# A change to a kernel

A Trainium2 kernel in Tile. Each change is traced through the code before it is run; then its result is given, and at the end why.

## The inputs

From the reference program:

~~~python
D_MODEL = 2048
BATCH = 1
SEQ = 512
DEPTH = 2
N_MIXERS = 2
N_ATTN_LAYERS = (DEPTH + 1) // 2
N_RWKV_LAYERS = DEPTH // 2
N_VRES_LAYERS = max(N_RWKV_LAYERS - 1, 0)
DA_HEAD_DIM = 128
DA_VALUE_DIM = 2 * DA_HEAD_DIM
DA_HEADS = D_MODEL // DA_VALUE_DIM
DA_WIDTH = DA_HEADS * DA_VALUE_DIM
DA_IN_COLS = 4 * DA_WIDTH
ROPE_THETA = 10000.0
Q_BLOCK = 128
RW_HEAD_DIM = 64
RW_HEADS = D_MODEL // RW_HEAD_DIM
RW_WIDTH = RW_HEADS * RW_HEAD_DIM
DECAY_RANK = max(32, int(round(1.8 * D_MODEL ** 0.5 / 32)) * 32)
ICLR_RANK = max(32, int(round(1.8 * D_MODEL ** 0.5 / 32)) * 32)
VRES_RANK = max(32, int(round(1.3 * D_MODEL ** 0.5 / 32)) * 32)
RW_IN_COLS = 4 * RW_WIDTH + DECAY_RANK + ICLR_RANK
RW_SPLITS = [RW_WIDTH, 2 * RW_WIDTH, 3 * RW_WIDTH, 4 * RW_WIDTH, 4 * RW_WIDTH + DECAY_RANK]
GN_EPS = 64e-5
NORM_EPS = 1e-6
kernel_name = "hybrid_diffattn_rwkv7_interleaved"
F32 = jnp.float32
~~~

The reference program's inputs, by name, type and shape:

~~~text
x: float32 [1, 512, 2048]
positions: int32 [1, 512]
norm_w: float32 [2, 2048]
da_w_in: float32 [1, 2048, 8192]
da_q_gain: float32 [1, 128]
da_k_gain: float32 [1, 128]
da_lam_q1: float32 [1, 128]
da_lam_k1: float32 [1, 128]
da_lam_q2: float32 [1, 128]
da_lam_k2: float32 [1, 128]
da_subln_w: float32 [1, 256]
da_w_out: float32 [1, 2048, 2048]
rw_w_in: float32 [1, 2048, 8384]
rw_mu: float32 [1, 8384]
rw_w0: float32 [1, 2048]
rw_decay_up: float32 [1, 96, 2048]
rw_a0: float32 [1, 2048]
rw_iclr_up: float32 [1, 96, 2048]
rw_k_k: float32 [1, 2048]
rw_k_a: float32 [1, 2048]
rw_r_k: float32 [1, 32, 64]
rw_gn_w: float32 [1, 2048]
rw_gn_b: float32 [1, 2048]
rw_w_out: float32 [1, 2048, 2048]
rw_vres_down: float32 [0, 2048, 64]
rw_vres_mu: float32 [0, 64]
rw_v0: float32 [0, 2048]
rw_vres_up: float32 [0, 64, 2048]
~~~

## The kernel

This version passes the check below. Parts that the changes do not touch are left out, as marked.

~~~python
import math
from contextlib import ExitStack
import numpy as np
import concourse.bacc as _bacc
import concourse.bass as bass
import concourse.tile as tile
from concourse import mybir
from concourse._compat import with_exitstack
from concourse.bass_utils import run_bass_kernel_spmd
from concourse.masks import make_identity
F32 = mybir.dt.float32
F32R = mybir.dt.float32r
# ... lines 13 to 19 left out
P = 128
# ... lines 21 to 23 left out
NT = T // P
NH = 8
# ... lines 26 to 45 left out
    y = sh[:].bitcast(F32)
    for i in range(3):
        nc.vector.tensor_mul(t[:], y, y)
        nc.vector.scalar_tensor_tensor(t[:], t[:], -0.5, v, ALU.mult, ALU.mult)
        o = out if i == 2 else y
        nc.vector.scalar_tensor_tensor(o, t[:], 1.5, y, ALU.add, ALU.mult)
def load_w(g, raw, block, k0, ks, queue=None):
    with g.tc.issue_after(g.last) if g.last and not queue else ExitStack():
        ld = (queue or g.nc.sync).dma_start(out=raw[:, ks, :], in_=block[:, k0 + ks.start : k0 + ks.stop, :])
    g.last = ld.ins if g.last and not queue else g.last
    return ld.ins
class Halves:
    def __init__(self, parts, n):
        self.parts, self.n = parts, n
    def __getitem__(self, at):
        return self.parts[at[1] // self.n][at[0], at[1] % self.n, at[2]]
@urgent
def split_w(g, block, kg, cols, k0, raw=None):
    nc = g.nc
    held = raw is not None and block is not None
    if raw is None:
        raw = g.wraw.tile([P, kg, cols], F32, name="wraw", tag="wraw")
        load_w(g, raw, block, k0, slice(0, kg))
    n = kg // 2
    his, los = [], []
    for k in range(0, kg, n):
        hi = g.wh.tile([P, n, cols], F32R, name="wh", tag="wh")
        lo = g.wl.tile([P, n, cols], F32R, name="wl", tag="wl")
        with ExitStack() as after:
            if held and k0 + k < 4:
                for ins in g.made[k0 + k - 1] if k0 + k else [g.made_prm]:
                    after.enter_context(g.tc.issue_after(ins))
            nc.scalar.copy(hi[:], raw[:, k : k + n])
            g.split = nc.vector.tensor_sub(lo[:], raw[:, k : k + n], hi[:].bitcast(F32)).ins
        his.append(hi)
        los.append(lo)
    return Halves(his, n), Halves(los, n)
def mm3(nc, out, aH, aL, bH, bL, start, stop, g=None, skip=False):
    for a, b, s, e in ((aH, bH, start, False), (aH, bL, False, False), (aL, bH, False, stop)):
        m = nc.tensor.matmul(out, a, b, start=s, stop=e, skip_group_check=skip)
        if g:
# ... lines 87 to 94 stand in the diff
            self.wait = next(self.steps, None)
        if g.state and g.later:
            with g.tc.issue_after(g.state.ins):
                g.later.pop(0)()
        g.state = None
        if self.wait is None:
            g.chains.remove(self)
    def finish(self, g):
        while self.wait is not None:
            with g.tc.issue_after(g.m.ins):
                self.step(g)
class Solve:
    def __init__(self, g, steps):
        self.steps = steps
        g.solve = self
        self.step(g)
    def step(self, g, m=None):
        g.at = m
        with g.tc.high_priority(offset=SOLVE):
            self.wait = next(self.steps, None)
        if self.wait is None:
            g.solve = None
    def finish(self, g):
        while self.wait is not None:
# ... lines 119 to 124 stand in the diff
            g.solve.step(g, m)
# ... lines 126 to 132 stand in the diff
    nc = g.nc
    pts = [g.pp.tile([P, 512], F32, name="pp", tag="pp") if t < npp else
           g.ps.tile([P, 512], F32, name="pt", tag="pb", bufs=2) for t in range(NT)]
    KG = 1024 // cols
    m = None
    for k0 in range(0, KT, KG):
        raw, fine = g.first.pop(0) if g.first else (None, False)
        if fine:
            more(1, None)
        wh, wl = split_w(g, block, KG, cols, k0, raw)
        slow = more and late and k0 + KG == KT
        by_k = fine or slow or 0 < k0 < KT - KG
        order = [(k, t) for k in range(KG) for t in range(NT)] if by_k else \
                [(k, t) for t in range(NT) for k in range(KG)]
        for i, (k, t) in enumerate(order):
            if more and (fine and i % 2 == 0 or i in (0, 2, 4)):
                more(1 + i // 2 if fine else k0 + (k + 1 + i % 4 // 2 if slow else KG + i // 2), m)
            kk = k0 + k
            s = slice(t * P, (t + 1) * P)
            m = mm3(nc, pts[t][:, :cols], aH[kk][:, s], aL[kk][:, s], wh[:, k, :], wl[:, k, :],
                    kk == 0, kk == KT - 1, g)
    return pts
def fetch_rows(g, pieces, queue, tag="junk", bufs=2):
    t = g.tmpc.tile([P, P], F32, name="prow", tag=tag, bufs=bufs)
    for r0, n, ap in pieces:
        queue.dma_start(out=t[r0 : r0 + n, :], in_=ap)
    return t
def load_rows(g, pieces, rows, queue=None, t=None, o=None):
    nc = g.nc
    t = t or fetch_rows(g, pieces, queue)
    ps = g.ps.tile([P, 512], F32, name="prp", tag="pa", bufs=2)
    nc.tensor.transpose(ps[:, :rows], t[:rows, :], g.ident[:rows, :rows])
    o = o or g.const.tile([P, rows], F32, name=f"prm{pieces[0][2].tensor.name}")
    g.made_prm = nc.vector.tensor_copy(o[:], ps[:, :rows]).ins
    return o
def rope_tables(g, aps):
    nc = g.nc
    c, tmp = g.lc, g.tmpc
    pos_i = tmp.tile([P, NT], I32, name="pos_i")
    nc.sync.dma_start(out=pos_i[:], in_=aps["positions"].rearrange("o (t p) -> (o p) t", p=P),)
    pos = tmp.tile([P, NT], F32, name="pos")
# ... lines 174 to 180 left out
    MAGIC = 12582912.0
    nc.vector.tensor_scalar(n[:], ang[:], 1.0 / (2 * math.pi), MAGIC, ALU.mult, ALU.add)
    nc.vector.tensor_scalar(n[:], n[:], MAGIC, None, ALU.subtract)
    rest = 2 * math.pi
    for bits in (4, 12, 20, None):
        part = rest if bits is None else math.floor(rest * 2 ** (bits - 2)) / 2 ** (bits - 2)
        rest -= part
        nc.vector.scalar_tensor_tensor(ang[:], n[:], -part, ang[:], ALU.mult, ALU.add)
    nc.vector.tensor_scalar(ang[:], ang[:], math.pi, -math.pi, ALU.min, ALU.max)
    sn = tmp.tile([P, NT, 64], F32, name="sn")
    cs = tmp.tile([P, NT, 64], F32, name="cs")
    nc.scalar.activation(sn[:], ang[:], AF.Sin)
    nc.scalar.activation(cs[:], ang[:], AF.Sin, scale=0.5)
    nc.vector.tensor_mul(cs[:], cs[:], cs[:])
    nc.vector.tensor_scalar(cs[:], cs[:], -2.0, 1.0, ALU.mult, ALU.add)
    g.C = c.tile([P, NT, 2, P], F32, name="ropeC")
    g.S = c.tile([P, NT, 2, P], F32, name="ropeS")
    for i, nm in enumerate(("da_q_gain", "da_k_gain")):
        gn = tmp.tile([P, P], F32, name="gain" + nm)
        nc.sync.dma_start(out=gn[:], in_=aps[nm][0].partition_broadcast(P))
        for t in range(NT):
            nc.vector.tensor_mul(g.C[:, t, i, 0:64], cs[:, t, :], gn[:, 0:64])
            nc.vector.tensor_mul(g.C[:, t, i, 64:128], cs[:, t, :], gn[:, 64:128])
            nc.vector.scalar_tensor_tensor(g.S[:, t, i, 0:64], sn[:, t, :], -1.0, gn[:, 64:128],
                                           ALU.mult, ALU.mult)
            nc.vector.tensor_mul(g.S[:, t, i, 64:128], sn[:, t, :], gn[:, 0:64])
def lambda_full(g, aps):
    nc = g.nc
    e = []
    for i in (1, 2):
        a = g.tmpc.tile([P, P], F32, name=f"lq{i}")
        b = g.tmpc.tile([P, P], F32, name=f"lk{i}")
        nc.sync.dma_start(out=a[:], in_=aps[f"da_lam_q{i}"][0].partition_broadcast(P))
        nc.sync.dma_start(out=b[:], in_=aps[f"da_lam_k{i}"][0].partition_broadcast(P))
        nc.vector.tensor_mul(a[:], a[:], b[:])
        s = g.tmpc.tile([P, 1], F32, name=f"ls{i}")
        nc.vector.reduce_sum(s[:], a[:], AX.X)
        nc.scalar.activation(s[:], s[:], AF.Exp)
        e.append(s)
    g.neglam = g.const.tile([P, 1], F32, name="neglam")
# ... lines 221 to 228 stand in the diff
def rope(g, q, t):
    nc, t1 = g.nc, q.t1s[t]
    t2 = g.work.tile([P, 512], F32, name="t2", tag="p1", bufs=1)
    for c in range(4):
        cs = slice(c * P, (c + 1) * P)
        nc.scalar.activation(t2[:, cs], t1[:, cs], AF.Square, scale=g.rstd0[:, t : t + 1],
                             accum_out=q.ss[:, t, c : c + 1])
    t1v = t1[:].rearrange("p (a b c) -> p a b c", a=2, b=2)
    t2v = t2[:].rearrange("p (a b c) -> p a b c", a=2, b=2)
    def tab(x, lo, hi):
        return x[:, t, :, None, lo:hi].to_broadcast([P, 2, 2, hi - lo])
    nc.vector.tensor_mul(t2v[:, :, :, 0:64], t1v[:, :, :, 64:128], tab(g.S, 0, 64))
    nc.vector.tensor_mul(t2v[:, :, :, 64:128], t1v[:, :, :, 0:64], tab(g.S, 64, 128))
    nc.vector.tensor_mul(t1v, t1v, tab(g.C, 0, P))
    nc.vector.tensor_add(t1[:], t1[:], t2[:])
def norm_qk(g, q):
    nc, ss, rr = g.nc, q.ss, q.rr
    nc.vector.tensor_scalar(ss[:], ss[:], 1.0 / P, EPS, ALU.mult, ALU.add)
    rsqrt(g, rr[:].rearrange("p t c -> p (t c)"), ss[:].rearrange("p t c -> p (t c)"), 4 * NT, "r16")
    nc.vector.tensor_mul(rr[:], rr[:], g.rstd0[:, :, None].to_broadcast([P, NT, 4]))
    nc.vector.tensor_scalar(q.sq[:], rr[:, :, 0:2], P ** -0.5, None, ALU.mult)
    for t in range(NT):
        for c in (2, 3):
            cs = slice(c * P, (c + 1) * P)
            nc.scalar.activation(q.t1s[t][:, cs], q.t1s[t][:, cs], AF.Copy, scale=rr[:, t, c : c + 1])
def head_qk(g, qk):
    q = QK(g)
    for t in range(NT):
        with g.tc.high_priority(offset=AHEAD):
            g.nc.scalar.copy(q.t1s[t][:], qk[t][:])
    for t in range(NT):
        rope(g, q, t)
    norm_qk(g, q)
    return q
def head_qkT(g):
    w = g.work
    return (w.tile([P, 4, T], F32R, name="qkT", tag="qkT", bufs=1),
            w.tile([P, 4, T], F32R, name="qkL", tag="qkL", bufs=1))
def keys(g, q, qkT, gap):
    for t in range(NT):
        turn_qk(g, q.t1s, *qkT, t)
        yield gap
def turn_qk(g, t1s, qkT, qkL, t):
    nc = g.nc
    pt = g.ps.tile([P, 512], F32, name="pt", tag="pb")
    for c in range(4):
        nc.tensor.transpose(pt[:, c * P : (c + 1) * P], t1s[t][:, c * P : (c + 1) * P], g.ident[:])
    ts = slice(t * P, (t + 1) * P)
    pv = pt[:].rearrange("p (c q) -> p c q", c=4)
    nc.scalar.copy(qkT[:, :, ts], pv)
    nc.vector.tensor_sub(qkL[:, :, ts], pv, qkT[:, :, ts].bitcast(F32))
class VG:
    def __init__(self, g):
        self.V = g.work.tile([P, NT, 256], F32R, name="V", tag="V", bufs=1)
        self.VL = g.work.tile([P, NT, 256], F32R, name="VL", tag="VL", bufs=1)
        self.G = g.work.tile([P, NT, 256], F32, name="G", tag="G", bufs=1)
    def convert(self, g, t, vg):
        nc, w, V, VL, G = g.nc, g.work, self.V, self.VL, self.G
# ... lines 287 to 292 left out
def attention(g, h, qkT, qkL, sq, vg, gap, rows=None, yT=None):
    nc, w = g.nc, g.work
    V, VL, G = vg.V, vg.VL, vg.G
    blocks = [Ctx() for _ in range(NT)]
    def scores(t):
# ... lines 298 to 302 left out
        for c in range(2):
            s = g.ps.tile([P, 512], F32, name="sc", tag="pa", bufs=2)
            ts = slice(t * P, (t + 1) * P)
            mm3(nc, s[:, :N], qkT[:, c, ts], qkL[:, c, ts], qkT[:, 2 + c, 0:N], qkL[:, 2 + c, 0:N], True, True)
# ... lines 307 to 321 left out
    def turn(t):
# ... lines 323 to 326 left out
        b.at = w.tile([P, 512], F32R, name="at", tag="at", bufs=1)
        b.al = w.tile([P, 512], F32R, name="al", tag="al", bufs=1)
        nc.scalar.copy(b.at[:, :N], pt[:, :N])
        nc.vector.tensor_sub(b.al[:, :N], pt[:, :N], b.at[:, :N].bitcast(F32))
    def weigh(t):
        b = blocks[t]
        o = g.ps.tile([P, 512], F32, name="o", tag="pc")
        for i in range(t + 1):
            bs = slice(i * P, (i + 1) * P)
            mm3(nc, o[:, :256], b.at[:, bs], b.al[:, bs], V[:, i, :], VL[:, i, :], i == 0, i == t)
# ... lines 337 to 343 left out
    def turn_y(t):
# ... lines 345 to 348 left out
        to = yT[:, :, ts] if yT is not None else w.tile([P, 2, P], F32, name="yT", tag="yT", bufs=1)
        for c in range(2):
            nc.scalar.activation(to[:, c, :], pt[:, c * P : (c + 1) * P], AF.Copy, scale=g.subw[:, c : c + 1])
        if yT is None:
# ... lines 353 to 366 left out
    if yT is not None:
# ... lines 368 to 378 left out
class Feed:
    def __init__(self, g, src, n, home):
        self.g, self.src, self.n, self.home, self.raw, self.rows = g, src, n, home, [], []
        self.load(6)
        self.split(4)
# ... lines 384 to 393 left out
class Tokens:
    def __init__(self, parts):
        self.parts = parts
    def __getitem__(self, at):
        return self.parts[at[1]][at[0], at[2]]
class Rows:
    def __init__(self, pairs, i):
        self.pairs, self.i = pairs, i
    def __getitem__(self, k):
        return self.pairs[k][self.i]
KP = 8
# ... lines 405 to 407 left out
class Seven:
    def __init__(self, g, aps):
        self.g, self.made = g, 0
        self.win = aps["da_w_in"]
        tags = [t for t in LOW for _ in range(LOW[t])]
        n = len(GROUPS)
        self.S = {nm: [g.low.tile([P, 2, 2, 256], F32R, name=nm, tag=t, bufs=LOW[t]) for t in tags[n * i : n * i + n]]
                  for i, nm in enumerate(("S1", "S2", "S4"))}
        self.T = g.work.tile([P, KP, 512], F32, name="T", tag="T", bufs=1)
    def banks(self):
        g = self.g
        self.B, self.A = [[g.pp.tile([P, 512], F32, name="pp", tag="pp") for _ in range(2)] for _ in range(2)]
        self.U, self.W = [[g.const.tile([P, 512], F32, name="u", tag=f"dd{i}{x}") for x in "HL"] for i in range(2)]
    def forms(self, n, _):
# ... lines 422 to 429 left out
    def form_sums(self, i):
# ... lines 431 to 433 left out
        tops, lows = [g.work.tile([P, 2, 512], F32, name="form", tag=("V", "VL", "G", "qkL")[(2 * i + x) % 3], bufs=1)
                      for x in range(2)]
        for o, kb in ((tops, k0), (lows, KP + k0)):
# ... lines 437 to 459 left out
    @property
    def ahead(self):
        return self.g.tc.high_priority(offset=AHEAD)
    def raw(self, n, k0, half, h):
        with self.ahead:
            raw = self.g.wraw.tile([P, n, 512], F32, name="wraw", tag="wraw")[:]
        self.fetch(raw, k0, half, h)
        return [raw]
    def prime(self, h):
        for k, n in GROUPS:
            self.fetch(self.T[:, k : k + n], KP + k, QH, h)
    def split(self, raws):
        g, out = self.g, []
        with self.ahead:
            for raw in raws:
                for k in range(raw.shape[1]):
                    hi = g.wh.tile([P, 512], F32R, name="wh", tag="wh")
                    lo = g.wl.tile([P, 512], F32R, name="wl", tag="wl")
                    g.nc.scalar.copy(hi[:], raw[:, k])
                    g.nc.vector.tensor_sub(lo[:], raw[:, k], hi[:].bitcast(F32))
                    out.append((hi, lo))
        return out
    def rows(self, k0, half):
        return lambda k, t: [x[k0 + k][:, half * 256 + t * P : half * 256 + t * P + P] for x in (self.g.hH, self.g.hL)]
    def form(self, nm):
        return lambda k, t: [self.S[nm][k // 2][:, k % 2, i, t * P : t * P + P] for i in range(2)]
    def product(self, out, lhs, raw, then=None, first=True, end=True):
        for k, n in GROUPS:
            raws = raw(k, n)
            for i, w in enumerate(self.split(raws)):
                for t in range(2):
                    mm3(self.g.nc, out[t][:], *lhs(k + i, t), w[0][:], w[1][:], first and k + i == 0,
                        end and k + i == KP - 1, self.g, True)
            if then:
                then(k, n, raws)
    def copy(self, out, ps):
        with self.g.tc.high_priority(offset=SCAN):
            for o, x in zip(out, ps):
                self.g.nc.scalar.copy(o[:], x[:])
    def take(self, out, x, y, op=ALU.add):
# ... lines 500 to 517 stand in the diff
            def then(k, n, raws):
                self.fetch(T[:, k : k + n], k0 + k, half, h, True)
            return then
        def renew(k, n, raws):
# ... lines 522 to 530 stand in the diff
            return held[-1]
        def widen(k, n, raws):
            for i, x in enumerate(raws):
                self.fetch(x, k + i, QH, h, True)
        P1 = self.rows(0, 1), tile_of, grow(0, VH)
        P2 = self.rows(0, 0), keep, widen
        P3 = self.rows(KP, 0), lambda k, n: self.raw(n, KP + k, VH, h)
        P4 = self.form("S2"), tile_of, grow(KP, VH)
        P5 = self.rows(KP, 1), tile_of, renew
        P6 = self.form("S1"), lambda k, n: held[k // 2]
        P7 = self.form("S4"), tile_of, grow(0, QH)
        sub = ALU.subtract
# ... lines 543 to 549 stand in the diff
            self.copy(U, B)
            self.product(B, *P7)
# ... lines 552 to 557 stand in the diff
            self.take(W, W, A)
            self.product(A, *P6)
            self.take(q01, q01, B, sub)
            self.take(W, W, B)
            self.product(B, *P5)
            qkT = scores()
            late = (W, B)
# ... lines 565 to 570 stand in the diff
            self.product(A, *P4, first=False)
            self.copy(W, B)
            self.product(B, *P6)
            self.take(q01, q01, A, sub)
            self.take(W, W, A)
            self.product(A, *P5)
            qkT = scores()
# ... lines 578 to 584 stand in the diff
        with g.tc.high_priority(offset=AHEAD if h == NH - 1 else 0):
            for t, x in ((2, W[0]), (3, W[1]), (0, U[0]), (1, U[1])):
                vg.convert(g, t, x)
        self.A, self.B = B, A
        return qkT + (q.sq, vg)
NS = 6
KG = 2
PLACES = {"11": (0, 0), "12": (0, 1), "21": (1, 0), "22": (1, 1)}
def sum_forms(g, src, i, rows, homes):
    nc = g.nc
    for r, k0 in zip(rows, (i * KG, NS + i * KG)):
        nc.gpsimd.dma_start(out=r, in_=src[k0 * P : (k0 + KG) * P, :].rearrange("(k p) t -> p k t", p=P))
    (a, b), (c, d) = [(r[:, :, 0:256], r[:, :, 256:512]) for r in rows]
    out = {}
    for nm, o, x, y, op in (("S1", d, b, d, ALU.subtract), ("S3", b, a, b, ALU.subtract),
                            ("S2", d, d, a, ALU.subtract), ("S4", c, c, d, ALU.add)):
        with g.tc.issue_after(g.rowsplit):
            nc.vector.tensor_tensor(out=o, in0=x, in1=y, op=op)
        tags = homes[i][nm]
        n = KG if len(tags) < 2 * KG else 1
        if len(tags) == 1:
            pool, t, m = tags[0]
            both = pool.tile([P, 2, n, 256], F32R, name="f" + nm, tag=t, bufs=m)
            at = [both[:, 0], both[:, 1]]
        else:
            at = [x[0].tile([P, n, 256], F32R, name="f" + nm, tag=x[1], bufs=x[2])[:] if type(x) is tuple else x
                  for x in tags]
        out[nm] = []
        for x in range(KG // n):
            hi, lo, v = at[2 * x], at[2 * x + 1], o[:, x * n : (x + 1) * n]
            nc.scalar.copy(hi, v)
            nc.vector.tensor_sub(lo, v, hi.bitcast(F32))
            out[nm] += [(hi[:, k], lo[:, k]) for k in range(n)]
    return out
def add_w(g, raw, w, k0, c):
    g.nc.gpsimd.dma_start(out=raw, in_=w[c // 512, :, k0 : k0 + KG, :], accum_op=ALU.add)
def seven(g, w, load, rows, sums, c1, c2, acc, Ts, banks, done, begin=None):
    nc = g.nc
    def products(out, lhs, wt, first, end):
        for k in range(KG):
            for t in range(2):
                aH, aL = lhs(k, t)
                mm3(nc, out[t][:], aH, aL, wt[0][:, k, :], wt[1][:, k, :], first and k == 0, end and k == KG - 1,
# ... lines 628 to 630 left out
    def prod(out, i, form, raw, first=False, end=False):
# ... lines 632 to 637 left out
        products(out, lhs, wt, first, end)
    def plain(i, c, *outs):
        k0 = 2 * NS + i * KG
        wt = split_w(g, None, KG, 512, 0, load(k0, c))
        for out, t0, first, end in outs:
            products(out, block(k0, t0), wt, first, end)
# ... lines 644 to 647 left out
    N = NS // KG
    last = N - 1
    X, y, z = banks(0), banks(1), banks(2)
    for i in range(N):
        load_w(g, Ts[i], w[c1 // 512], i * KG, slice(0, KG))
        prod(X, i, "11", Ts[i], i == 0, i == last)
# ... lines 654 to 663 left out
    for i in range(N):
        prod(y, i, "S1", Ts[i], i == 0, i == last)
# ... lines 666 to 668 left out
    for i in range(N):
        prod(X, i, "S2", Ts[i], end=i == last)
# ... lines 671 to 682 left out
    for i in range(N):
        prod(X, i, "S3", b22[i], end=i == last)
# ... lines 685 to 687 left out
    for i in range(N):
        if i == last and begin:
            begin(g.m)
        prod(z, i, "22", Ts[i], i == 0, i == last)
    take("21", z)
    done("21")
def loader(g, w, homes):
    homes = list(homes)
    def load(k0, c):
        homes.append(homes.pop(0))
        pool, tag, bufs = homes[-1]
# ... lines 699 to 706 left out
def layer0(g, aps):
# ... lines 708 to 710 left out
    with ExitStack() as cx:
# ... lines 712 to 716 left out
        def load_x(xt, cs, at):
            with tc.issue_after(g.last) if g.last else ExitStack():
                g.last = nc.sync.dma_start(
                    out=xt[:, :, at], in_=aps["x"][0, :, cs].rearrange("(t p) c -> p t c", p=P)).ins
        def load_first(k0, ks, queue=None):
            return load_w(g, g.first[k0 // 2][0], aps["da_w_in"][0, 0], k0, ks, queue)
        warm = g.ps.tile([P, 512], F32, name="warm", tag="pa", bufs=2)
        def warm_up(n, m=None):
            for _ in range(n):
# ... lines 726 to 728 left out
        with tc.high_priority(offset=AHEAD):
            xs += [xp.tile([P, NT, 512], F32, name=f"x{cb}") for cb in range(4)]
            g.first += [(g.wraw.tile([P, 2, 512], F32, name="wraw", tag="wraw"), i == 0) for i in range(3)]
            at = lambda k, n: (xs[k // 4], slice(k * P, (k + n) * P), slice(k % 4 * P, (k % 4 + n) * P))
            load_x(*at(0, 1))
            warmed = warm_up(5)
            g.prm_a = load_rows(g, [(0, 32, aps["norm_w"].rearrange("l (k p) -> (l k) p", p=P))], 32, nc.scalar)
            first = load_first(0, slice(0, 1), nc.scalar)
# ... lines 737 to 739 left out
            with tc.issue_after(first):
                nc.scalar.copy(on[:], on[:])
            load_x(*at(1, 1))
            load_first(0, slice(1, 2))
            load_x(*at(2, 1))
            load_first(2, slice(0, 2))
            load_x(*at(3, 1))
            load_x(*at(4, 2))
            load_first(4, slice(0, 2))
            for k in range(6, KT, 2):
                load_x(*at(k, 2))
        g.last = None
        g.hH, g.hL, g.made = [], [], []
        def more(n, m):
            for k in range(len(g.hH), min(n, KT)):
                ps = g.ps.tile([P, 512], F32, name="xT", tag="pa", bufs=2)
                cb, c0 = k // 4, k % 4 * P
                for t in range(NT):
                    with tc.issue_after(m.ins if m else warmed):
                        last = nc.tensor.transpose(ps[:, t * P : (t + 1) * P], xs[cb][:, t, c0 : c0 + P], g.ident[:])
                if k == 0:
                    warm_up(7, last.ins)
                with tc.high_priority(offset=AHEAD):
                    g.made.append(make_h(g, ps, k))
        qk0 = unit_tok(g, g.hH, g.hL, aps["da_w_in"][0, 0], 512, more=more)
        sc = g.tmpc.tile([P, NT, 4], F32, name="ssc")
        for cb in range(4):
            for t in range(NT):
                junk = xp.tile([P, 512], F32, name="junkx", tag="junkx")
                with tc.issue_after(g.made[min(4 * cb + 4 + t, KT - 1)][0]):
                    nc.scalar.activation(junk[:], xs[cb][:, t, :], AF.Square, accum_out=sc[:, t, cb : cb + 1])
        nc.vector.reduce_sum(ss[:], sc[:], AX.X)
        nc.vector.tensor_scalar(ss[:], ss[:], 1.0 / D, EPS, ALU.mult, ALU.add)
        g.rstd0 = g.const.tile([P, NT], F32, name="rstd0")
        g.hrstd0 = g.const.tile([P, NT], F32, name="hrstd0")
        rsqrt(g, g.rstd0[:], ss[:], NT, "r4")
        nc.vector.tensor_scalar(g.hrstd0[:], g.rstd0[:], 0.5, None, ALU.mult)
        with tc.issue_after(g.made[9][0]), tc.issue_after(g.made[9][1]):
            rope_tables(g, aps)
            lambda_full(g, aps)
        g.subw = g.lc.tile([P, 2], F32, name="subw")
        nc.sync.dma_start(out=g.subw[:], in_=aps["da_subln_w"][0].rearrange("(c p) -> p c", p=P))
        with tc.issue_after(g.made[9][1]):
            nc.vector.tensor_scalar(g.subw[:], g.subw[:], 1.0 - LAMBDA_INIT, None, ALU.mult)
        g.mask = g.lc.tile([P, T], BF16, name="mask")
        nc.gpsimd.memset(g.mask[:], 0.0)
        nc.gpsimd.affine_select(out=g.mask[:], in_=g.mask[:], compare_op=ALU.is_ge, fill=NEG,
                                base=(NT - 1) * P, pattern=[[-1, T]], channel_multiplier=1)
    with ExitStack() as cx:
        g.work = cx.enter_context(tc.tile_pool(name="work", bufs=2))
        u = Seven(g, aps)
        q, qkT = head_qk(g, qk0), head_qkT(g)
        Chain(g, keys(g, q, qkT, 20), 112)
        vg = unit_tok(g, g.hH, g.hL, aps["da_w_in"][0, 1], 512, more=u.forms, late=False)
        for c in list(g.chains):
            c.finish(g)
        out = VG(g)
        for t in range(NT):
            out.convert(g, t, vg[t])
        before = qkT + (q.sq, out)
        g.tmpc = g.work
        Chain(g, rwkv_consts(g, aps))
# ... lines 802 to 808 stand in the diff
                    Tt[:, k % 4])
        rows = feed.rows
        ch = Chain(g, attention(g, NH - 1, *before, 22, rows, Tt[:, 4:6]), 12)
        def all_rows(n, m):
            feed(n, m)
            if n >= KT - 1:
                ch.finish(g)
        yH, yL = Rows(rows, 0), Rows(rows, 1)
        g.ssx = g.const.tile([P, NT, 4], F32, name="ssx")
        g.hH, g.hL, xs = [], [], []
        def new_x(cb):
            w = g.work
            if cb < 2:
                xq = w.tile([P, NT, 512], F32, name="xq", tag=("qkT", "qkL")[cb], bufs=1)
            elif cb == 2:
                xq = Tokens([w.tile([P, 512], F32, name="xq", tag="t1", bufs=4) for _ in range(NT)])
            else:
                both = [w.tile([P, 2, 512], F32, name="xq", tag=t, bufs=1) for t in ("VL", "V")]
                xq = Tokens([x[:, i] for x in both for i in range(2)])
            for t in range(NT):
                nc.sync.dma_start(out=xq[:, t, :], in_=aps["x"][0, t * P : (t + 1) * P, cb * 512 : cb * 512 + 512])
            xs.append(xq)
            return xq
        def store_x(cb, t):
            xr = xs[cb][:, t, :]
            junk = g.ps.tile([P, 512], F32, name="junkx", tag="pb")
            with tc.high_priority(offset=SCAN if cb > 1 else 0):
                nc.scalar.activation(junk[:], xr, AF.Square, accum_out=g.ssx[:, t, cb : cb + 1])
            nc.scalar.dma_start(out=g.xd[t * P : (t + 1) * P, cb * 512 : cb * 512 + 512], in_=xr)
        sums = []
        one = lambda *tags: [(g.const if t[:2] == "dd" else g.low if t in LOW else g.work, t, LOW.get(t, 1))
                             for t in tags]
        homes = ({"S1": one("dd0H", "dd0L"), "S2": one("BKT"), "S4": one("BKT"), "S3": one("VS")},
                 {"S1": one("VS"), "S2": one("AR"), "S4": one("AR"), "S3": one("AR")},
                 {"S1": one("BK"), "S2": one("LT"), "S4": one("dd1H", "dd1L"), "S3": one("p0", "p1")})
        def all_sums(n, _):
            if n >= 4 * len(sums) + 2 and len(sums) < NS // KG:
                sums.append(sum_forms(g, g.yd, len(sums), [Tt[:, 2 * i : 2 * i + 2] for i in range(2)], homes))
        for cb in range(2):
            pts = unit_tok(g, yH, yL, aps["da_w_out"][cb], 512, more=(all_rows, all_sums)[cb],
                           late=cb == 0)
# ... lines 850 to 859 left out
        def banks(i):
            if i < 2:
                return [g.pp.tile([P, 512], F32, name="pp", tag="pp") for _ in range(2)]
            return [g.ps.tile([P, 512], F32, name="z", tag="pa", bufs=2) for _ in range(2)]
        load = loader(g, aps["da_w_out"], ((g.wraw, "wraw", 3), (g.work, "G", 1), (g.wraw, "wraw", 3),
                                              (g.wraw, "wraw", 3)))
        rs = g.work.tile([P, NT], F32, name="rs1", tag="al", bufs=1)
        ss = g.work.tile([P, NT], F32, name="ss1", tag="yT", bufs=1)
# ... lines 868 to 888 left out
        def half_h(k, half, m, bank=(g.ps, "pa", 2)):
            ps = bank[0].tile([P, 512], F32, name="xT", tag=bank[1], bufs=bank[2])
            for i in range(2):
                xq, c0 = xs[(k + i) // 4], (k + i) % 4 * P
                for t in range(2):
                    tt, at = 2 * half + t, (2 * i + t) * P
                    if c0 == 0 and half:
                        scale((k + i) // 4, tt)
                    with tc.issue_after(m.ins) if m else ExitStack():
                        nc.tensor.transpose(ps[:, at : at + P], xq[:, tt, c0 : c0 + P], g.ident[:])
# ... lines 899 to 920 left out
        for i, (k, half) in enumerate(turns):
# ... lines 922 to 935 left out
        for i in range(2):
            m = shift_mix(g, pts[i], RK, g.mut[:, i : i + 1], g.omut[:, i : i + 1], "t1", 4)
# ... lines 938 to 941 left out
def make_h(g, ps, col, k=None, half=None):
# ... lines 943 to 946 left out
    s = slice(0, T) if half is None else slice(256 * half, 256 * half + 256)
    hh, hl = [x[-1 if k is None else k][:, s] for x in (g.hH, g.hL)]
# ... lines 949 to 952 left out
def split_act(g, src, pool, tag):
    nc = g.nc
    hh = pool.tile(list(src.shape), F32R, name="sH" + tag, tag=tag + "H", bufs=1)
    hl = pool.tile(list(src.shape), F32R, name="sL" + tag, tag=tag + "L", bufs=1)
# ... lines 957 to 959 left out
def unit_chan(g, block, cols, step=P, more=None, behind=(), pts=None):
    nc = g.nc
    n = cols // step
    pts = pts or [g.pp.tile([P, 512], F32, name="pp", tag="pp") for _ in range(n)]
    KG = 8 if cols == P else 4
    m = None
    for k0 in range(0, KT, KG):
        wh, wl = split_w(g, block, KG, cols, k0)
        for k, c in [(k, c) for k in range(KG) for c in range(n)]:
            s = slice(c * step, (c + 1) * step)
            kk = k0 + k
            if more and c == 0:
                more(kk + 2, m)
            m = mm3(nc, pts[c][:step, :], wh[:, k, s], wl[:, k, s], g.hH[kk][:], g.hL[kk][:],
                    kk == 0, kk == KT - 1, g)
            for at, follow in behind:
                if 3 * kk + 3 == at:
# ... lines 977 to 979 left out
def shift_mix(g, ps, rows, mu, omu, tag, bufs=2):
    nc, w = g.nc, g.work
# ... lines 982 to 992 left out
def rwkv_consts(g, aps):
# ... lines 994 to 997 left out
    pbs = [(16 * i, 16, r16(r)) for i, r in enumerate(rows)]
# ... lines 999 to 1022 left out
    for nm, first, second in (("bk_s0", "hkk", "hka"), ("bk_b0", "hkk", "omka"),
                              ("bk_s1", "hka", "hkk"), ("bk_b1", "omka", "hkk")):
        o = c.tile([P, 16], F32, name="prm_" + nm)
        nc.vector.tensor_copy(o[:C], g.prm[first][:C])
# ... lines 1027 to 1029 left out
def rwkv_masks(g):
# ... lines 1031 to 1047 left out
    bones = g.work.tile([P, P], F32, name="bones", tag="X", bufs=1)
# ... lines 1049 to 1063 left out
def soon(g, pieces=None):
    pieces = g.soon if pieces is None else pieces
    while pieces:
        pieces.pop(0)()
def stage1(g, j, k, up):
    nc, w = g.nc, g.work
# ... lines 1070 to 1073 left out
    for i, nm in enumerate(("hw0", "ha0")):
# ... lines 1075 to 1100 left out
    def queries():
        soon(g)
        nc.vector.tensor_mul(p.f[:], p.f[:], k[:])
        nc.vector.scalar_tensor_tensor(p.AR[:, :, 0, :], ch(k[:]), col("nkk"), p.E[:, :, 0:C], ALU.mult, ALU.mult)
        nc.vector.tensor_mul(l[:], ch(k[:]), l[:])
        g.soon.append(scales)
# ... lines 1107 to 1110 left out
    def keys():
        soon(g)
        nc.vector.tensor_mul(p.BK[:], p.BK[:], l[:, :, None, :].to_broadcast([P, NC_, 2, C]))
        k2 = w.tile([P, T], F32, name="k2", tag="thg", bufs=1)
        nc.scalar.activation(k2[:], k[:], AF.Square, scale=col("kk"))
        p.k2 = split_act(g, k2[:], w, "x")
        nc.vector.tensor_add(p.gam[:, 0 : NC_ - 1], m[:, 0 : NC_ - 1], m[:, 1:NC_])
        nc.scalar.activation(p.gam[:, 0 : NC_ - 1], p.gam[:, 0 : NC_ - 1], AF.Exp)
    g.later += [decays, queries, keys]
# ... lines 1120 to 1129 left out
def gram(g, j, p):
    nc, w, BK = g.nc, g.work, p.BK
    p.G = w.tile([P, NC_, 2, 2, C], F32, name="G1", tag="G1", bufs=2)
    halves = []
    for c0, tag in ((0, "pb"), (4, "pc")):
        gp = [g.ps.tile([P, 512], F32, name="gp", tag=tag, bufs=2) for _ in range(2)]
# ... lines 1136 to 1156 left out
def norms(g, j, p, m):
    nc, w = g.nc, g.work
# ... lines 1159 to 1189 left out
def behind(g, ins, m=None):
    m = m or g.at
# ... lines 1192 to 1194 left out
def t_solve(g, j, p):
    nc, w = g.nc, g.work
# ... lines 1197 to 1234 left out
def t_first(g, j, p):
    nc, w = g.nc, g.work
# ... lines 1237 to 1239 left out
    N = NC_ * HALF
# ... lines 1241 to 1244 left out
    for _, _, _, hi in BLOCKS:
        nc.scalar.copy(p.X[hi], px[hi, :N].rearrange("p (c s) -> p c s", c=NC_))
    for h, b0, _, _ in BLOCKS:
        r_ = slice(b0, b0 + C)
        nc.scalar.copy(p.G[r_, :, 0, h, :], p.AR[r_, :, 0, :])
def t_second(g, j, p):
    nc, TT, px = g.nc, g.TT[j % 2], p.px
    N = NC_ * HALF
# ... lines 1253 to 1256 left out
    for h, b0, lo, _ in BLOCKS:
        nc.scalar.copy(TT[lo, :, h, HALF:C], px[lo, N:].rearrange("p (c s) -> p c s", c=NC_))
GAP_X, GAP_T = 19, 8
def stage_v(g, j, p, vps):
    nc, w = g.nc, g.work
# ... lines 1262 to 1269 left out
def turn_values(g, p):
    nc, w, v = g.nc, g.work, p.v
# ... lines 1272 to 1279 left out
def gate(g, j, gps, tag="v"):
    nc, w = g.nc, g.work
# ... lines 1282 to 1286 left out
def gated(g, j, p, gt, last=False):
    assert p.done
    g.nc.vector.tensor_mul(gt[:], gt[:], p.y[:])
    if last:
# ... lines 1291 to 1293 left out
def chain(g, j, p, delay, gap, gap_s, others=(), whole=False):
    def steps():
# ... lines 1296 to 1301 left out
    p.chain = Chain(g, steps(), delay)
    return p.chain
def scan_pair(g, j, p, gap, gap_s, others):
    nc, w, VS = g.nc, g.work, p.VS
# ... lines 1306 to 1348 left out
def outputs(g, j, p):
    nc = g.nc
    p.Y = [g.ps.tile([P, 512], F32, name="Y", tag="pc", bufs=2) for _ in range(2)]
    place = lambda h, c: p.Y[h][c % 2 * C : c % 2 * C + C, c // 2 * C : c // 2 * C + C]
    for c in range(NC_):
        for h, _ in HEADS:
# ... lines 1355 to 1360 left out
def centre(g, p):
    nc, w, Y = g.nc, g.work, p.Y
# ... lines 1363 to 1369 left out
def normal(g, p):
    nc, w, yc = g.nc, g.work, p.yc
# ... lines 1372 to 1392 left out
def layer1(g, aps):
    nc, tc = g.nc, g.tc
    with ExitStack() as cx:
        g.lc = cx.enter_context(tc.tile_pool(name="lc1", bufs=1))
        g.work = cx.enter_context(tc.tile_pool(name="work1", bufs=2))
        rwkv_masks(g)
        w = g.work
        g.ys = [w.tile([P, T], F32, name="y", tag="y", bufs=4) for _ in range(4)]
# ... lines 1401 to 1425 left out
        for j in range(D // P):
# ... lines 1427 to 1457 left out
            def finished(m, i=j - LAG):
                with tc.issue_after(m.ins):
                    gated(g, i, pairs[i], held)
                g.ys.extend((held, pairs[i].y))
            if j:
                gps = proj(3, j - 1, behind=[(36, finished)] if j >= LAG else ())
                held = gate(g, j - 1, gps, None)
# ... lines 1465 to 1467 left out
        gts = [held, gate(g, j, proj(3, j), "E")]
# ... lines 1469 to 1491 left out
        def all_sums(n, _):
            if n >= 4 * len(sums) + 2 and len(sums) < NS // KG:
                if sums:
                    both = w.tile([P, 2, KG, 512], F32, name="frow", tag="G1", bufs=2)
                    frow = [both[:, i] for i in range(2)]
                else:
                    frow = [g.low.tile([P, KG, 512], F32, name="frow", tag=t, bufs=1)[:] for t in ("LT", "BK")]
                sums.append(sum_forms(g, g.yd2, len(sums), frow, homes))
        yH, yL = Rows(rows, 0), Rows(rows, 1)
        for cb in range(2):
            cs = slice(cb * 512, (cb + 1) * 512)
            pts = unit_tok(g, yH, yL, aps["rw_w_out"][cb], 512, 2, more=(all_rows, all_sums)[cb],
                           late=cb == 0)
            for t in range(NT):
                if not cb:
                    xr = w.tile([P, 512], F32, name="xr1", tag=("r", "k", "th0", "th1")[t], bufs=1)
                elif t % 2 == 0:
                    xr = wide = g.low.tile([P, 2, 512], F32, name="xr1", tag="AR", bufs=3)
                xr = wide[:, t % 2, :] if cb else xr
                nc.sync.dma_start(out=xr[:], in_=g.xd[t * P : (t + 1) * P, cs])
                nc.vector.tensor_add(xr[:], xr[:], pts[t][:])
                nc.scalar.dma_start(out=aps["out"][t * P : (t + 1) * P, cs], in_=xr[:])
        acc = {}
        for nm in ("11", "21", "22", "12"):
            t, c = PLACES[nm]
            a = g.low.tile([P, 2, 512], F32, name="acc", tag="AR", bufs=3)
            nc.sync.dma_start(out=a[:], in_=g.xd[t * 256 : t * 256 + 256, 1024 + c * 512 : 1536 + c * 512].rearrange(
                "(t p) c -> p t c", p=P))
            acc[nm] = [a[:, i, :] for i in range(2)]
        def done(nm):
            t, c = PLACES[nm]
            for i, a in enumerate(acc[nm]):
                r0 = (2 * t + i) * P
                nc.scalar.dma_start(out=aps["out"][r0 : r0 + P, 1024 + c * 512 : 1536 + c * 512], in_=a)
        def banks(i):
            if i == 0:
                return [g.pp.tile([P, 512], F32, name="pp", tag="pp") for _ in range(2)]
            return [g.ps.tile([P, 512], F32, name="pt", tag=("pb", "pc")[i - 1], bufs=2) for _ in range(2)]
        Ts = [flat(x) for x in g.TT] + [g.low.tile([P, KG, 512], F32, name="T2", tag="BK", bufs=1)]
        load = loader(g, aps["rw_w_out"], ((g.wraw, "wraw", 3), (w, "G1", 2), (g.wraw, "wraw", 3), (g.low, "LT", 1),
                                              (g.wraw, "wraw", 3), (w, "G1", 2)))
        seven(g, aps["rw_w_out"], load, rows, sums, 1024, 1536, acc, Ts, banks, done)
@with_exitstack
# ... lines 1535 to 1541 stand in the diff
    g.wl = ctx.enter_context(tc.tile_pool(name="wlp", bufs=4))
    g.low = ctx.enter_context(tc.tile_pool(name="low", bufs=1))
    g.const = ctx.enter_context(tc.tile_pool(name="const", bufs=1))
    g.wraw = ctx.enter_context(tc.tile_pool(name="wrawp", bufs=3))
    g.small = ctx.enter_context(tc.tile_pool(name="small", bufs=3))
    dr = ctx.enter_context(tc.tile_pool(name="dr", bufs=1, space=DRAM))
    g.yd = dr.tile([D, T], F32, name="yd")
    g.yd2 = dr.tile([D, T], F32, name="yd2")
    g.xd = aps["x1"] if "x1" in aps else dr.tile([T, D], F32, name="xd")
    g.nd = dr.tile([2, 2, 2, NG, NC_, HALF], F32, name="nd")
    g.ident = g.const.tile([P, P], F32, name="ident")
    make_identity(nc, g.ident)
    for n, layer in ((4, layer0), (2, layer1)):
        with tc.tile_pool(name="pp", bufs=n, space=PSUM) as g.pp, \
                tc.tile_pool(name="ps", bufs=1, space=PSUM) as g.ps:
            layer(g, aps)
_INS = ["x", "positions", "norm_w", "da_w_in", "da_q_gain", "da_k_gain", "da_lam_q1", "da_lam_k1", "da_lam_q2",
        "da_lam_k2", "da_subln_w", "da_w_out", "rw_w_in", "rw_mu", "rw_w0", "rw_decay_up", "rw_a0", "rw_iclr_up",
        "rw_k_k", "rw_k_a", "rw_r_k", "rw_gn_w", "rw_gn_b", "rw_w_out"]
ORDERS = {1: (1, 0, 2), 2: (2, 1, 0, 3), 3: (2, 3, 1, 0, 4), 4: (4, 2, 1, 0, 3, 5)}
def kernel(**inputs):
    nc = _bacc.Bacc("TRN2", target_bir_lowering=False, num_devices=1, dynamic_dma_scratch_size=1024)
    arrays, aps = {}, {}
    given = {n: np.ascontiguousarray(inputs[n]) for n in _INS}
    blocks = lambda a, *n: np.ascontiguousarray(a.reshape(KT, P, *n).transpose(*ORDERS[len(n)]))
    win, given["rw_lora"] = np.split(given["rw_w_in"][0], [4 * D], axis=1)
    given["da_w_in"] = blocks(given["da_w_in"][0], 2, 2, NH, 256).reshape(NH, 2, P, KT, 512)
    given["rw_w_in"] = blocks(win, 4, D // P, P)
    given["rw_lora"] = blocks(given["rw_lora"], 2 * RK)
    for n in ("da_w_out", "rw_w_out"):
        given[n] = blocks(given[n][0], 4, 512)
    given["inv_freq"] = (np.float32(10000.0) ** (-np.arange(0, P, 2, dtype=np.float32) / np.float32(P))).astype(
        np.float32)
    for n, a in given.items():
        arrays[f"in_{n}_dram"] = a
        aps[n] = nc.dram_tensor(f"in_{n}_dram", a.shape, mybir.dt.from_np(a.dtype), kind="ExternalInput").ap()
    aps["out"] = nc.dram_tensor("out_0_dram", (T, D), F32, kind="ExternalOutput").ap()
    with tile.TileContext(nc) as tc:
        body(tc, nc, aps)
    r = run_bass_kernel_spmd(nc, [arrays], core_ids=[0])
    return r.results[0]["out_0_dram"].reshape(1, T, D)
~~~

## The check

Each version is built for the chip and then run in the instruction-level simulator with its race detector on. The run must end, and the outputs must be finite and agree with the reference within bounds. A version can fail by a data race, a semaphore race, a deadlock, NaN or inf, wrong values, a read of memory that it has not written, or a refusal by the build. The simulator fills memory that was never written with NaN and refuses most reads of bytes that still belong to an earlier tile. Tile gives a tile its slot at its first write; tiles of one tag take their slots in the order in which the code first writes them, while other ready work may be reordered; a deadlock over slots is found when the kernel is built.

## Change 1, to the kernel above

~~~diff
--- before.py
+++ after.py
@@ -87,8 +87,8 @@
             tick(g, m)
     return m
 class Chain:
-    def __init__(self, g, steps, delay=0):
-        self.steps, self.wait = steps, delay
+    def __init__(self, g, steps, delay=0, at=0):
+        self.steps, self.wait, self.at = steps, delay, at
         g.chains.append(self)
     def step(self, g):
         with g.tc.high_priority(offset=SCAN):
@@ -119,6 +119,7 @@
             self.step(g)
 def tick(g, m):
     g.m = m
+    g.ticks += 1
     if g.solve:
         g.solve.wait -= 1
         if g.solve.wait <= 0:
@@ -126,7 +127,7 @@
     if g.chains:
         c = g.chains[0]
         c.wait -= 1
-        if c.wait <= 0:
+        if c.wait <= 0 and g.ticks >= c.at:
             with g.tc.issue_after(m.ins):
                 c.step(g)
 def unit_tok(g, aH, aL, block, cols, npp=NT, more=None, late=True):
@@ -221,8 +222,9 @@
     nc.vector.tensor_sub(g.neglam[:], e[1][:], e[0][:])
     nc.vector.tensor_scalar(g.neglam[:], g.neglam[:], LAMBDA_INIT, None, ALU.subtract)
 class QK:
-    def __init__(self, g):
-        self.t1s = [g.work.tile([P, 512], F32, name="t1", tag="t1", bufs=4) for _ in range(NT)]
+    def __init__(self, g, n=NT):
+        self.more = lambda n: [g.work.tile([P, 512], F32, name="t1", tag="t1", bufs=4) for _ in range(n)]
+        self.t1s = self.more(n)
         self.sq = g.small.tile([P, NT, 2], F32, name="sq", tag="sq")
         self.ss = g.small.tile([P, NT, 4], F32, name="ss", tag="ss", bufs=2)
         self.rr = g.small.tile([P, NT, 4], F32, name="rr", tag="rr", bufs=2)
@@ -500,18 +502,17 @@
         with self.g.tc.high_priority(offset=SCAN):
             for o, a, b in zip(out, x, y):
                 self.g.nc.vector.tensor_tensor(out=o[:], in0=a[:], in1=b[:], op=op)
-    def queries(self, q):
+    def queries(self, q, last):
         for t in range(NT):
             rope(self.g, q, t)
         norm_qk(self.g, q)
         qkT = head_qkT(self.g)
-        Chain(self.g, keys(self.g, q, qkT, 9), 56)
+        turning = Chain(self.g, keys(self.g, q, qkT, 4 if last else 9), 1, self.g.ticks + 32)
+        self.turning = None if last else turning
         return qkT
     def head(self, h):
         g, A, B, U, W, T = self.g, self.A, self.B, self.U, self.W, self.T
-        q = QK(g)
-        q01, q23 = q.t1s[:2], q.t1s[2:]
-        held = []
+        q, q01, q23, held = QK(g, 0), [], [], []
         def tile_of(k, n):
             return [T[:, k : k + n]]
         def grow(k0, half):
@@ -522,9 +523,10 @@
             if h + 1 < NH:
                 self.fetch(T[:, k : k + n], KP + k, QH, h + 1)
         def keep(k, n):
-            if k:
+            if k + n < KP:
                 held.append(self.raw(n, k, VH, h))
             else:
+                q23.extend(q.more(2))
                 held.append([x[:, None, :] for x in q23])
                 for i, x in enumerate(held[0]):
                     self.fetch(x, k + i, VH, h)
@@ -543,7 +545,8 @@
         def scores():
             self.take(q01, q01, A if h == 1 else B)
             self.take(q23, A if h == 1 else B, W, sub)
-            return self.queries(q)
+            q.t1s = q01 + q23
+            return self.queries(q, h == NH - 1)
         if h == 1:
             self.product(B, *P3)
             self.product(A, *P2)
@@ -552,6 +555,7 @@
             self.copy(W, A)
             self.take(U, U, A)
             self.product(A, *P1)
+            q01.extend(q.more(2))
             self.copy(q01, B)
             self.take(q01, q01, W, sub)
             self.product(B, *P4)
@@ -565,6 +569,7 @@
         else:
             self.product(B, *P7)
             self.product(A, *P2, end=False)
+            q01.extend(q.more(2))
             self.copy(q01, B)
             self.product(B, *P1)
             self.copy(U, A)
@@ -578,7 +583,7 @@
             self.product(B, *P3)
             self.take(W, W, A)
             late = (U, B)
-        for c in list(g.chains):
+        for c in [c for c in g.chains if c is not self.turning]:
             c.finish(g)
         vg = VG(g)
         self.take(late[0], *late)
@@ -802,7 +807,7 @@
         g.chains[0].step(g)
         u.banks()
         for h in range(1, NH):
-            Chain(g, attention(g, h - 1, *before, 37), 28 if h > 1 else 1)
+            Chain(g, attention(g, h - 1, *before, 36), 14 if h > 1 else 1)
             before = u.head(h)
         Tt = g.work.tile([P, KP, 512], F32, name="Tt", tag="T", bufs=1)
         feed = Feed(g, g.yd, KT - 2, lambda k: g.work.tile([P, T], F32, name="yr", tag="t1", bufs=4)[:] if k & 4 else
@@ -1535,7 +1540,7 @@
 def body(ctx, tc, nc, aps):
     g = Ctx()
     g.nc, g.tc = nc, tc
-    g.last, g.first = None, []
+    g.last, g.first, g.ticks = None, [], 0
     g.chains, g.later, g.soon, g.late, g.state, g.solve = [], [], [], [], None, None
     g.hp = ctx.enter_context(tc.tile_pool(name="hp", bufs=16))
     g.wh = ctx.enter_context(tc.tile_pool(name="whp", bufs=4))
~~~

### Trace

1. The hunks, in order.
 - `Chain.__init__` gains `at=0`, kept as `self.at`.
 - `tick` adds `g.ticks += 1`, and the step of `g.chains[0]` now also needs `g.ticks >= c.at`.
 - `QK.__init__` gains `n=NT` and a `self.more` lambda over tag `t1` (4 buffers, [128,512] F32).
 - `queries(q, last)` builds the `keys` chain with gap 4 or 9, delay 1 and `at = ticks + 32`, and sets `self.turning`.
 - `head` makes `QK(g, 0)` with `q01`, `q23`, `held` as empty lists.
 - `keep` tests `k + n < KP` instead of `k`, and takes the two `q23` tiles in its else branch.
 - `scores` joins `q01 + q23` into `q.t1s`.
 - Both branches of `head` call `q01.extend(q.more(2))` before `self.copy(q01, B)`.
 - The finishing loop skips `self.turning`.
 - The attention chain uses gap 36 and delay 14.
 - `body` sets `g.ticks = 0`.

2. `at` and `ticks`. `g.ticks` is set in `body` before any layer runs, so the first `tick` finds it. For a chain with `at=0` the new test is always true, so it behaves as before. `finish` loops on `wait is not None` and does not look at `at`, so a chain cannot remain held there. This closes.

3. `self.turning`. Is it read before it is set? The loop `for c in [c for c in g.chains if c is not self.turning]` follows the `if h == 1 ... else ...` branches. Both of them contain `qkT = scores()`, which calls `queries` and so sets the name. On the last head it is None, so every chain is finished. On other heads the turning chain stays in `g.chains`. The next head's attention chain is appended behind it, and `tick` steps only `g.chains[0]`, so `qkT` is turned before the attention reads it. This closes on `c = g.chains[0]`.

4. `QK(g, 0)`. The lambda's own parameter shadows `n`, and `self.more(0)` gives an empty list. `sq`, `ss` and `rr` are still made. `head_qk` calls `QK(g)` with `n=NT`, so it gets four tiles as before. In `scores`, `q.t1s = q01 + q23` gives four tiles provided both lists hold two. `q01` gets two just before `self.copy(q01, B)`, which writes them with `scalar.copy`, so they are written before `take` reads them. `q23` depends on `keep`.

5. `keep`, before the change. `GROUPS` is left out, but its form is constrained. `product` sets the start flag on `k + i == 0` and the stop flag on `k + i == KP - 1`, with `KP = 8`. P6 indexes `held[k // 2]`, and `self.S[nm][k // 2]` holds two k per tile, `len(GROUPS)` tiles per form. That gives (0,2), (2,2), (4,2), (6,2). In the old code the trip k = 0 went to the else branch. `held` was empty there, so `held.append([...q23])` made that entry `held[0]`. The loop `for i, x in enumerate(held[0]): self.fetch(x, k + i, VH, h)` therefore loaded rows 0 and 1 into the two `q23` tiles.

6. `keep`, after the change, by hand.
 - k = 0, n = 2: 2 < 8, so `held.append(self.raw(2, 0, VH, h))`. `raw` makes one `wraw` tile of [128,2,512], fetches into it and returns `[raw]`. `held[0]` is now that one-element list.
 - k = 2 and k = 4: 4 < 8 and 6 < 8, so two more `wraw` tiles follow.
 - k = 6: 8 < 8 is false, so the else branch runs. `q23.extend(q.more(2))` makes two fresh `t1` tiles, and `held.append([x[:, None, :] for x in q23])` puts them at `held[3]`.
 The loop, however, is unchanged: `for i, x in enumerate(held[0])`. Which entry does it fill? `held[0]` is group 0's `wraw` list, not the new entry. It makes one trip, `self.fetch(raw0, 6, VH, h)`, with a [128,2,512] destination. That is a shape `raw` also passes, so nothing in the printed code rejects it.

7. Does anything else write the `q23` tiles before they are read? `keep` ends with `return held[-1]`, which is the two [128,1,512] views of `q23`. `product` then runs `self.split(raws)`, whose first access to each view is `g.nc.scalar.copy(hi[:], raw[:, k])`, with `tensor_sub` behind it. The `then` of P2 is `widen`, which calls `self.fetch(x, k + i, QH, h, True)`, but only after the split and its matmuls, and judging by the `True` flag it accumulates onto existing contents. `scores` writes `q23` through `take` later still. So the first access to each new `q23` tile is a read, and no DMA or engine has filled it.

8. What do those bytes hold? Tag `t1` has four slots. Layer 0's `head_qk` wrote all four by `nc.scalar.copy(q.t1s[t][:], ...)` for head 0, and the first `Seven.head`, h = 1, is where P2 first runs. The new `q23` tiles have no write of their own before the read. The bytes of any slot they are given are therefore an earlier tile's, or never written under this tile. The check refuses such a read. It happens at h = 1, in the fourth group of P2, on every schedule, because the missing load is missing from the program and is not merely unordered.

9. Side effect on group 0. The fetch of rows 6 and 7 into `held[0]` follows `widen`'s accumulate for group 0, so it destroys the sum that P6 takes through `held[k // 2]` at k = 0. That would give wrong values by itself, but it is met later than the read in step 7. Tile tracks the accesses to that `wraw` tile, so it is not a race.

10. The remaining timing of `t1`. With the turning chain running into the next head, its transposes of the old `t1s` must be traced before the new tiles take the slots. The chain's first step comes about 32 ticks after `queries`, and the rest at gap 9, so four steps take about 59 ticks. One product has 8 × 2 `mm3` calls of three matmuls each. The exact place of `tick` inside `mm3` is partly left out; if it runs per matmul, that is 48 ticks per product. The `q23` tiles of the next head come in the fourth group of the second product, near 84 ticks, and `q01` later. That leaves room, and the deferred `more` calls fit that aim. No deadlock follows from the printed lines.

11. Gap 36 and delay 14 on the attention chain move only when pieces are issued, and `finish` traces any that are left. The loop at the end of `head` still finishes the attention chain before the new `VG`, so the last accesses of the old V, VL and G are traced before the new tiles are first written.

12. Weighing. The certain fault is the stale index in `enumerate(held[0])`: the last group's `q23` tiles are never loaded, and `split` reads them at h = 1. The overwritten `held[0]` would give wrong values later. The forecast is a refused read of memory that this tile never had written. NaN turning up, or a build refusal for a tile without a first write, are lesser alternatives for the same fault.

Verdict before the run: it reads memory that it has not written, or goes out of bounds (chance of passing: 3 in 100).

### Result

The version read memory that it had not written, or went out of bounds.

~~~text
RuntimeError: Attempt to read data for sbuf tensor t1_1481 (id: 287) accessed memory that's potentially conflicting with
  - t1_719 (line 226, id: 141)
~~~

## Trying a fix

Steps 6 to 8 found this fault: t1_1481 is read with no write of its own, so its bytes still belong to t1_719, the tile to which the message gives line 226. The repair must fill the entry just appended, `held[-1]`, which also spares the first group's tile.

~~~diff
--- before.py
+++ after.py
@@ -529,5 +529,5 @@
                 q23.extend(q.more(2))
                 held.append([x[:, None, :] for x in q23])
-                for i, x in enumerate(held[0]):
+                for i, x in enumerate(held[-1]):
                     self.fetch(x, k + i, VH, h)
             return held[-1]
~~~

Both new `t1` tiles now get a load before `split` reads them, with one row block each, and the sum in `held[0]` stays whole for P6. The `wraw` count stays at three held tiles. The new risk is a slot wait: the loads need old `t1` tiles freed near tick 84, while the four turning steps likely end by tick 59 even after h = 1. A second fault in the chain timing could still show, but the margin favours a pass. Chance of passing: 88 in 100.

The patched version passed the check.

The run confirms that loading `held[-1]` ends the refused read and that no second fault stood behind it in the simulator; the patched version was not run on a chip. The patch cures the fault: it supplies the missing load, adds no ordering and gives up no part of the change. The left-out `GROUPS` is still inferred, so the forecast's three held `wraw` tiles rest on it.

## Why change 1 failed

A tile taken from a pool holds nothing of its own until something writes it, and the check refuses most reads of bytes that still belong to an earlier tile. Tile orders the accesses that the code makes; it cannot supply a load that the code leaves out. Before the change, `held` was empty when the else branch ran, so index 0 and the entry just appended were the same.

A chip would be harmed: by the code, no load of those rows into `q23` exists, so the product would use whatever bytes the slots held, and `held[0]` would be overwritten before P6 uses it.

The trace in hindsight. The forecast was right. Steps 6 and 7 decided it: `held[0]` no longer names the new entry, and the first access to the `q23` tiles is a read. Step 5 inferred the groups, since `GROUPS` is left out; with another grouping the last one still meets `k + n < KP` as false.

Step 10 is wrong that the place of `tick` in `mm3` is partly left out: the kernel prints `if g:` inside the loop and the diff prints `tick(g, m)` under it, so there is one tick per matmul and 48 per product. Its 84 ticks hold from `queries` only after h = 1, since in the else branch `self.product(B, *P3)` adds 48 more after `scores()`. Its 32 and 59 ticks also hold only if no attention chain stands in front, since `tick` steps only `g.chains[0]`. In the else branch the `q23` tiles then come near tick 132, so the room still grows. The pass of the patched version shows that the chain timing builds and runs.

Step 8's "The new `q23` tiles have no write of their own before the read" comes from the code and fits the message, which names an earlier `t1` tile as owner of the bytes. Its h = 1 is not named by the message.

Step 9's overwritten `held[0]` is a second effect of the same index. It is absent from the patched version, which fetches into `held[-1]`; no run showed it alone.

To carry over. When a change moves a branch from the first trip of a loop to a later one, recheck every fixed index such as `held[0]` that meant the entry just appended, and confirm that each tile taken there is still written before its first read.
